# A change to a kernel

A Trainium2 kernel in Tile for eight cores. Each change is traced through the code before it is run; then its result is given, and at the end why.

## The inputs

From the reference program:

~~~python
D_MODEL = 1024
BATCH = 1
SEQ = 512
DEPTH = 1
PLE_DIM = 256
HEAD_DIM = 64
BRANCH_WIDTH = D_MODEL // 2
N_BRANCHES = 3
NSA_HEADS = BRANCH_WIDTH // HEAD_DIM
NSA_KV_GROUPS = 2
NSA_HPG = NSA_HEADS // NSA_KV_GROUPS
NSA_KV_WIDTH = NSA_KV_GROUPS * HEAD_DIM
NSA_GATE_WIDTH = 3 * NSA_HEADS
CMP_BLOCK = 32
CMP_STRIDE = 16
CMP_HIDDEN = 2 * HEAD_DIM
SEL_BLOCK = 64
SEL_TOPK = 16
WINDOW = 512
Q_BLOCK = 128
SG_GROUPS = 8
SG_CHUNK = 128
RWKV_HEADS = BRANCH_WIDTH // HEAD_DIM
DECAY_LORA = 64
AAA_LORA = 64
RK_SHIFT_WIDTH = 3 * BRANCH_WIDTH + DECAY_LORA + AAA_LORA
IN_SIZES = (BRANCH_WIDTH, 6 * NSA_KV_WIDTH, NSA_GATE_WIDTH, BRANCH_WIDTH,
            BRANCH_WIDTH, BRANCH_WIDTH, BRANCH_WIDTH,
            RK_SHIFT_WIDTH, BRANCH_WIDTH, N_BRANCHES * D_MODEL)
N_IN = 7 * BRANCH_WIDTH + 6 * NSA_KV_WIDTH + NSA_GATE_WIDTH + RK_SHIFT_WIDTH + N_BRANCHES * D_MODEL
NORM_EPS = 1e-6
LN_EPS = 1e-5
GN_EPS = 64e-5
MASK_NEG = -1e30
FORCE_BONUS = 1e4
~~~

The reference program's inputs, by name, type and shape, before any split over the cores:

~~~text
x: bfloat16 [1, 512, 1024]
p: bfloat16 [1, 1, 512, 256]
norm_g: bfloat16 [1, 1024]
w_in: bfloat16 [1, 1024, 9112]
cmp_w1: bfloat16 [1, 2, 32, 64, 128]
cmp_w2: bfloat16 [1, 2, 128, 64]
cmp_pe: bfloat16 [1, 2, 32, 64]
sg_ln_g: bfloat16 [1, 512]
sg_ln_b: bfloat16 [1, 512]
sg_w: bfloat16 [1, 8, 128, 128]
sg_b: bfloat16 [1, 8, 128]
rk_mu: bfloat16 [1, 1664]
rk_w0: bfloat16 [1, 512]
rk_w2: bfloat16 [1, 64, 512]
rk_a0: bfloat16 [1, 512]
rk_a2: bfloat16 [1, 64, 512]
rk_kk: bfloat16 [1, 8, 64]
rk_ka: bfloat16 [1, 8, 64]
rk_rk: bfloat16 [1, 8, 64]
rk_lnx_g: bfloat16 [1, 512]
rk_lnx_b: bfloat16 [1, 512]
w_branch: bfloat16 [1, 3, 512, 1024]
w_o: bfloat16 [1, 1024, 1024]
ple_norm_g: bfloat16 [1, 1024]
w_ple_gate: bfloat16 [1, 1024, 1024]
w_ple_proj: bfloat16 [1, 256, 1024]
final_norm_g: bfloat16 [1024]
~~~

## The kernel

This version passes the check below. Parts that the changes do not touch are left out, as marked.

~~~python
import concourse.bass as bass
from concourse import mybir
from concourse.replica_groups import get_cc_xor_peer_info
AF = mybir.ActivationFunctionType
ALU = mybir.AluOpType
AX = mybir.AxisListType
BF = mybir.dt.bfloat16
F32 = mybir.dt.float32
I8 = mybir.dt.int8
U8 = mybir.dt.uint8
GROUP = [list(range(8))]
E_OFF = 38.8
HALF_RATE = 0.5 * 0.6065306597126334
def input_shard_spec():
    ax = ("core_a", "core_b", "hbm")
    return {
        "sg_w": (None, ax, None, None),
        "sg_b": (None, ax, None),
        "rk_kk": (None, ax, None),
        "rk_ka": (None, ax, None),
        "rk_rk": (None, ax, None),
        "rk_w0": (None, ax),
# ... lines 23 to 31 left out
def kernel(tc, ins, outs):
    nc = tc.nc
    V, S, T, G = nc.vector, nc.scalar, nc.tensor, nc.gpsimd
    out = outs[0]
    W = ins["w_in"][0].rearrange("(a p) c -> p a c", p=128)
    with tc.sbuf_pool(name="sb", bufs=1) as sb, tc.sbuf_pool(name="rot", bufs=2) as rot, tc.psum_pool(name="ps", bufs=8) as pp:
# ... lines 38 to 41 left out
        def sbt(name, shape, dt=BF):
            if name in share:
                return sb.tile(shape, dt, name=name, tag=share[name])
            return sb.tile(shape, dt, name=name)
        cnt = [0]
        def ps(shape, dt=F32):
            cnt[0] += 1
            return pp.tile(shape, dt, name=f"ps{cnt[0]}", tag="ps")
# ... lines 50 to 66 left out
        NB = 9
        vinB = sbt("vinB", [NB, 128])
        mu = ins["rk_mu"][0]
        def dup(src):
            return src.unsqueeze(0).broadcast_to([2, 64]).unsqueeze(0)
        def row(r):
            return vinB[r:r + 1, :].rearrange("a (d c) -> a d c", d=2)
# ... lines 74 to 79 left out
        def wload(dst, off, idx=None):
            nc.sync.dma_start(dst, W[:, :, bass.ds(off + (pid if idx is None else idx) * 64, 64)])
        wA = sbt("wA", [128, 8, 128])
        nc.sync.dma_start(wA[:], W[:, :, 4888:5016])
# ... lines 84 to 90 left out
        nc.sync.dma_start(row(8), dup(ins["rk_rk"][0, 0]))
        nc.sync.dma_start(lw2[0:64], ins["rk_w2"][0].unsqueeze(1).broadcast_to([64, 2, 64]))
        nc.sync.dma_start(lw2[64:128], ins["rk_a2"][0].unsqueeze(1).broadcast_to([64, 2, 64]))
        wR = sbt("wR", [128, 8, 64])
        wload(wR[:], 3352)
# ... lines 96 to 134 left out
        nc.sync.dma_start(wPP[:], ins["w_ple_proj"][0].rearrange("(a p) c -> p a c", p=128))
        wB = [sbt(f"wB{n}", [128, 4, 1024]) for n in range(3)]
        wO = sbt("wO", [128, 8, 1024])
        def pieces(dst, src, n):
            v = src.rearrange("(r p) c -> p r c", p=128)
            return [nc.sync.dma_start(dst[:, r:r + 1, :], v[:, r:r + 1, :]) for r in range(n)]
        def wbload(n):
            return pieces(wB[n], ins["w_branch"][0, n], 4)
        wbload(1)
        late_loads = wbload(2) + pieces(wO, ins["w_o"][0], 8) + wbload(0)
# ... lines 145 to 147 left out
        def behind(dma, inst):
            info = mybir.DependencyInfo(mybir.DependencyClass.Sync, mybir.DependencyReason.DATA)
            tc.add_manual_dep(dma.ins, inst.ins.name, info, reason="bulk load behind the statistics exchange")
# ... lines 151 to 203 left out
        def warm_pe(n, width=512):
            pw = ps([128, 512])
            for _ in range(n):
                T.matmul(pw[:, 0:width], zeros[:, 0:128], zeros[:, 0:width], start=True, stop=True)
        warm_pe(8)
        junk = [[rot.tile([128, 512], BF, name=f"junk{i}{e}", tag=f"junk{e}") for e in range(2)] for i in range(4)]
        for i in range(4):
            S.activation(junk[i][0][:], x_sb[:, i, 0:512], AF.Square, accum_out=ssum[:, i:i + 1])
        def combine(g):
            q = slice(2 * g, 2 * g + 2)
            V.scalar_tensor_tensor(ssum[:, q], ssum[:, q], 1.0 / 1024, ssb[:, q], ALU.mult, ALU.add)
            G.tensor_tensor(rstd[:, q], ssum[:, q], nhalf[:, 0:2], ALU.pow)
        def diags(g):
            for i in (2 * g, 2 * g + 1):
                V.tensor_scalar(diag[:, i, :], ident[:], rstd[:, i:i + 1], None, ALU.mult)
# ... lines 219 to 224 left out
        for g in range(2):
            for kk in range(4):
# ... lines 227 to 233 left out
                if kk % 2 == 0:
                    V.tensor_tensor(dst, ph[:], normg[:, 2 * kk:2 * kk + 2].unsqueeze(2).broadcast_to([128, 2, 256]), ALU.mult)
                    if g == 0 and kk == 0:
                        diags(1)
                else:
                    for e in range(2):
                        S.activation(dst[:, e, :], ph[:, e, :], AF.Copy, scale=normg[:, 2 * kk + e:2 * kk + e + 1])
# ... lines 241 to 246 left out
        V.tensor_scalar(omu[:], vec[:, 0:4], -1.0, 1.0, ALU.mult, ALU.add)
        hb = sbt("hb", [128, 2], F32)
        V.tensor_scalar(hb[:], vec[:, 4:6], 0.5, None, ALU.mult)
        gs = sbt("gs", [128, 2], F32)
        V.tensor_scalar(gs[:, 0:1], vec[:, 7:8], 0.5, None, ALU.mult)
        V.tensor_scalar(gs[0:64, 1:2], vec[0:64, 7:8], 0.5, None, ALU.mult)
        V.tensor_scalar(gs[64:128, 1:2], vec[64:128, 7:8], -0.5, 1.0, ALU.mult, ALU.add)
        def proj(pj, w, parts, lo=0, hi=8):
            m = min(w.shape[2], 128)
            for a in range(lo, hi):
                for o in range(0, parts, m):
                    T.matmul(pj[o:o + m, :], w[:, a, :], hT[:, a, :], start=a == 0, stop=a == 7, skip_group_check=True)
        def mix_a(name, col, pj, parts):
            tmp = rot.tile([128, 520], BF, name=name + "_t", tag="mixt")
            V.memset(tmp[0:parts, 7:8], 0.0)
            S.activation(tmp[0:parts, 8:520], pj[0:parts, :], AF.Copy, scale=vec[0:parts, col:col + 1])
            return tmp
        def mix_b(name, col, pj, tmp, parts):
            res = sbt(name, [128, 512])
            V.scalar_tensor_tensor(res[0:parts, :], pj[0:parts, :], omu[0:parts, col:col + 1], tmp[0:parts, 7:519], ALU.mult, ALU.add)
            return res
        def mm(dst, lhs, rhs):
            T.matmul(dst, lhs, rhs, start=True, stop=True)
        def rowb(i):
            return rows[:, i, :].unsqueeze(1).broadcast_to([128, 4, 64])
        tht = sbt("tht", [128, 4, 195], F32)
        sil = sbt("sil", [128, 4, 192])
        tv = sbt("tv", [128, 4, 128])
        vx = sbt("vx", [128, 4, 2, 66])
        G.memset(vx[:, :, :, 64:66], 1.0)
        hsil = sbt("hsil", [128, 4, 64])
        mgr = sbt("mgr", [128, 8, 192])
        y0 = sbt("y0", [128, 4, 64])
        y1 = sbt("y1", [128, 4, 64])
        yr = [sbt(f"yr{n}", [128, 9, 64]) for n in range(3)]
        ysend = [sbt(f"ysend{n}", [128, 8, 64]) for n in range(3)]
        def send(n):
            with tc.collective(replica_groups=GROUP, shared_outs=[yr[n][:]], sems=1) as cc:
                (recv,) = cc.sems
                inc = cc.remote_dma_broadcast_einops(yr[n][0:64, 1:9, :], ysend[n][0:64], remote_sem=recv, rearrange="R p S f -> S p R f")
                inc += cc.remote_dma_broadcast_einops(yr[n][64:128, 0:8, :], ysend[n][64:128], remote_sem=recv, rearrange="R p S f -> S p R f")
                cc.wait_inc(recv, inc, acquire=[yr[n][:]])
        def turn(n, y):
            p = ps([128, 4, 128], BF)
            for i in range(4):
                for h in range(2):
                    T.transpose(p[h * 64:(h + 1) * 64, i, :], y[:, i, :], ident[:])
            S.copy(ysend[n][:].rearrange("p (a s) f -> p a (s f)", s=2), p[:])
        def bft(name):
            return sbt(name, [128, 8, 64])
        tl = {}
        mgv = mgr[:].rearrange("p r (m f) -> p (r m) f", m=3)
        def tail_x():
            pxo = ps([128, 8, 64], BF)
            for j in range(8):
                T.transpose(pxo[:, j, :], xo_in[:, j * 128:(j + 1) * 128], ident[0:64, 0:64])
            tl["xoT"] = bft("xoT")
            S.copy(tl["xoT"][:], pxo[:])
            ppt = ps([128, 4, 64], BF)
            for k in range(2):
                T.transpose(ppt[:, k, :], p_in[:, k * 128:(k + 1) * 128], ident[0:64, 0:64])
            T.transpose(ppt[:, 2, 0:8], vinC[:], ident[0:8, 0:8])
            tl["pT"] = sbt("pT", [128, 2, 64])
            V.tensor_copy(tl["pT"][:], ppt[:, 0:2, :])
            tl["vecC"] = sbt("vecC", [128, 8], F32)
            V.tensor_copy(tl["vecC"][:], ppt[:, 2, 0:8])
            ps2 = tl["pairsum"] = sbt("pairsum", [128, 2, 64], F32)
            for h in range(2):
                G.tensor_tensor(ps2[:, h, :], identf[:, 0:64], identf[:, 64:128], ALU.add)
        def tail_ple():
            ppp = ps([128, 512])
            for k in range(2):
                for h in range(2):
                    T.matmul(ppp[h * 64:(h + 1) * 64, :], tl["pT"][:, k, :], wPP[:, k, h * 512:(h + 1) * 512], start=k == 0, stop=k == 1, skip_group_check=True)
            tl["ple"] = sbt("ple", [128, 512])
            S.copy(tl["ple"][:], ppp[:])
        def pX_init():
            tl["pX"] = [ps([128, 4, 64]) for h in range(2)]
            for h in range(2):
                T.matmul(tl["pX"][h][:], twoI[:], tl["xoT"][:, 4 * h:4 * h + 4, :], start=True, stop=False, skip_group_check=True)
        def zmm(n, h):
            if h == 0 or n != 1:
                tl["z", n] = ps([128, 8, 64])
            for j in range(4 * h, 4 * h + 4):
                for r in range(4):
                    T.matmul(tl["z", n][:, j, :], wB[n][:, r, j * 128:(j + 1) * 128], yr[n][:, 2 * r + 1, :], start=r == 0, stop=r == 3)
        def zgate(n, h):
            if h == 0:
                tl["t", n] = bft(f"t{n}")
            q = slice(4 * h, 4 * h + 4)
            V.scalar_tensor_tensor(tl["t", n][:, q], mgv[:, 8 * n + 4 * h:8 * n + 4 * h + 4, :], 1.0, tl["z", n][:, q], ALU.add, ALU.mult)
        def omm(n, h, last=False):
            for j in range(8):
                for k in range(4 * h, 4 * h + 4):
                    T.matmul(tl["pX"][j // 4][:, j % 4, :], wO[:, k, j * 128:(j + 1) * 128], tl["t", n][:, k, :], start=False, stop=last and k == 7, skip_group_check=True)
        def background():
            stats = sbt("stats", [128, 4, 6], F32)
            gates = sbt("gates", [128, 4, 3], F32)
            mv_st = sbt("mv_st", [128, 4, 2], F32)
            st_all = sbt("st_all", [128, 8, 8], F32)
            def tok_evac(i, pt):
                V.bn_stats(stats[:, i, :], pt[:, 64:128])
                S.activation(tht[:, i, :], pt[:, 256:451], AF.Tanh, scale=0.5)
                V.bn_aggr(mv_st[:, i, :], stats[:, i, :])
                S.copy(tv[:, i, :], pt[:, 0:128])
                V.scalar_tensor_tensor(sil[:, i, :], tht[:, i, 0:192], 1.0, pt[:, 256:448], ALU.add, ALU.mult)
                return S.copy(vx[:, i, :, 0:64], pt[:, 128:256].rearrange("p (b f) -> p b f", b=2))
            prev = None
            for i in range(4):
                pt = ps([128, 452])
                for h in range(4):
                    for a in range(2 * h, 2 * h + 2):
                        T.matmul(pt[:, 0:451], hT[:, a, i * 128:(i + 1) * 128], wT[:, a, 0:451], start=a == 0, stop=a == 7)
                    if h == 1 and prev is not None:
                        tok_evac(i - 1, prev)
                    yield
                prev = pt
            ppe = ps([128, 32], BF)
            for v in range(2):
                T.transpose(ppe[v * 64:(v + 1) * 64, :], pe_in[:, v, :], ident[0:32, 0:32])
            pc = ps([128, 512])
            proj(pc, wC, 128, 0, 2)
            yield
            proj(pc, wC, 128, 2, 4)
            ev = tok_evac(3, prev)
            for d in late_loads:
                behind(d, ev)
            ms_loc = sbt("ms_loc", [128, 4], F32)
            G.tensor_tensor(ms_loc[:], mv_st[:, :, 0], mv_st[:, :, 0], ALU.mult)
            G.tensor_tensor(mv_st[:, :, 1], mv_st[:, :, 1], ms_loc[:], ALU.add)
            with tc.collective(replica_groups=GROUP, shared_outs=[st_all[:]], sems=1) as cc:
                (recv,) = cc.sems
                inc = cc.remote_dma_broadcast_einops(st_all[:], mv_st[:].rearrange("p a b -> p (a b)"), remote_sem=recv, repeat="R p f -> S p R f")
                cc.wait_inc(recv, inc, acquire=[st_all[:]])
            V.tensor_scalar(hsil[:], sil[:, :, 128:192], 0.5, None, ALU.mult)
            usg = sbt("usg", [128, 4, 64])
            V.scalar_tensor_tensor(usg[:], tv[:, :, 0:64], 0.5, sil[:, :, 64:128], ALU.mult, ALU.mult)
            V.tensor_scalar(gates[:], tht[:, :, 192:195], 0.25, 0.25, ALU.mult, ALU.add)
            peT = sbt("peT", [128, 2, 16])
            V.tensor_copy(peT[:].rearrange("p a b -> p (a b)"), ppe[:])
            yield
            proj(pc, wC, 128, 4, 6)
            yield
            proj(pc, wC, 128, 6, 8)
            yield
            sgm_w = sbt("sgm_w", [128, 128])
            G.affine_select(sgm_w[:], sgw[:], [[-1, 128]], ALU.is_ge, 0.0, base=0, channel_multiplier=1)
            pk = ps([128, 512])
            proj(pk, wS, 128, 0, 2)
            yield
            proj(pk, wS, 128, 2, 4)
            yield
            kcv = sbt("kcv", [128, 32, 16])
            S.copy(kcv[:].rearrange("p a b -> p (a b)"), pc[:])
            kpe = sbt("kpe", [128, 2, 32, 16])
            for o in range(2):
                V.tensor_tensor(kpe[:, o], kcv[:], peT[:, o, :].unsqueeze(1).broadcast_to([128, 32, 16]), ALU.add)
            proj(pk, wS, 128, 4, 6)
            yield
            proj(pk, wS, 128, 6, 8)
            pwt = ps([128, 130], BF)
            T.transpose(pwt[:, 0:128], sgm_w[:], ident[:])
            T.transpose(pwt[:, 128:129], sgb_in[:], ident[0:1, 0:1])
            yield
            phs = [ps([128, 32]) for v in range(2)]
            for l in range(16):
                for v in range(2):
                    lo, hi = v * 64, (v + 1) * 64
                    T.matmul(phs[v][:, 0:31], w1[lo:hi, l, :], kpe[lo:hi, 0, 0:31, l], start=l == 0, stop=False, skip_group_check=True)
            sgwT = sbt("sgwT", [128, 128])
            S.copy(sgwT[:], pwt[:, 0:128])
            sgb = sbt("sgb", [128, 1], F32)
            V.tensor_copy(sgb[:], pwt[:, 128:129])
# ... lines 420 to 431 left out
            def score(b, i):
                lo, hi = b * 64, (b + 1) * 64
                n = (i + 1) * 128
                sc = sc_t[b, i] = ps([128, 512])
                T.matmul(sc[:, 0:n], qT[lo:hi, i * 128:(i + 1) * 128], kT[lo:hi, 0:n], start=True, stop=False, skip_group_check=True)
                T.matmul(sc[:, n - 128:n], ident[:], mask_neg[:], start=False, stop=True, skip_group_check=True)
            def smax(b, i):
                V.reduce_max(mx[:, b, i:i + 1], sc_t[b, i][:, 0:(i + 1) * 128], axis=AX.X)
                V.tensor_scalar(nmx[:, b, i:i + 1], mx[:, b, i:i + 1], -0.125, None, ALU.mult)
            def expo(b, i):
                n = (i + 1) * 128
                pr = pr_t[b, i] = rot.tile([128, 512], BF, name=f"pr{b}{i}", tag="pr")
                S.activation(pr[:, 0:n], sc_t[b, i][:, 0:n], AF.Exp, bias=nmx[:, b, i:i + 1], scale=0.125)
            def trans(b, i):
                ptr = ps([128, 4, 128], BF)
                for k in range(i + 1):
                    T.transpose(ptr[:, k, :], pr_t[b, i][:, k * 128:(k + 1) * 128], ident[:])
                prT = prT_t[b, i] = rot.tile([128, 4, 128], BF, name=f"prT{b}{i}", tag="prT")
                if (b + i) % 2 == 0 or (b, i) == (1, 0):
                    S.copy(prT[:, 0:i + 1, :], ptr[:, 0:i + 1, :])
                else:
                    V.tensor_copy(prT[:, 0:i + 1, :], ptr[:, 0:i + 1, :])
            def av(b, i):
                if pos[b] is None or (b, i) == (1, 0):
                    pos[b] = ps([128, 4, 66])
                for k in range(i + 1):
                    T.matmul(pos[b][:, i, 0:65], prT_t[b, i][:, k, :], vx[:, k, b, 0:65], start=k == 0, stop=k == i)
            mg = sbt("mg", [128, 8, 3, 64])
            pms = {}
            def mg_mm(m, h):
                if h == 0:
                    pms[m] = ps([128, 512])
                for a in range(4 * h, 4 * h + 4):
                    T.matmul(pms[m][:], wM[:, a, m * 128:(m + 1) * 128], hT[:, a, :], start=a == 0, stop=a == 7)
            def mg_ev(m):
                S.activation(mg[:, :, m, :], pms[m][:].rearrange("p (s f) -> p s f", s=8), AF.Tanh, scale=0.5)
            gsil = sbt("gsil", [128, 4, 64])
            G.tensor_tensor(gsil[:], sil[:, :, 0:64], gates[:, :, 2:3].broadcast_to([128, 4, 64]), ALU.mult)
            vn = sbt("vn", [128, 4, 64])
            mean = sbt("mean", [128, 4], F32)
            srs = sbt("srs", [128, 4], F32)
            def sg_stats():
                sums = sbt("sums", [128, 4, 2], F32)
                V.tensor_reduce(sums[:].rearrange("p a b -> p (a b)"), st_all[:].rearrange("p r f -> p f r"), axis=AX.X, op=ALU.add)
                var = sbt("var", [128, 4], F32)
                V.tensor_scalar(mean[:], sums[:, :, 0], 0.125, None, ALU.mult)
                mm2 = sbt("mm2", [128, 4], F32)
                V.tensor_tensor(mm2[:], mean[:], mean[:], ALU.mult)
                V.scalar_tensor_tensor(var[:], sums[:, :, 1], 0.125, mm2[:], ALU.mult, ALU.subtract)
                V.tensor_scalar(var[:], var[:], 0.0, 1e-5, ALU.max, ALU.add)
                G.tensor_tensor(srs[:], var[:], nhalf[:, 0:4], ALU.pow)
            def sg_norm():
                for i in range(4):
                    V.tensor_scalar(vn[:, i, :], tv[:, i, 64:128], mean[:, i:i + 1], srs[:, i:i + 1], ALU.subtract, ALU.mult)
                V.tensor_tensor(vn[:], vn[:], rowb(0), ALU.mult)
                V.tensor_tensor(vn[:], vn[:], rowb(1), ALU.add)
            hids = []
            def cmp_a():
                for v in range(2):
                    hth = sbt(f"hth{v}", [128, 31], F32)
                    S.activation(hth[:], phs[v][:, 0:31], AF.Tanh, scale=0.5)
                    hh = sbt(f"hh{v}", [128, 31], F32)
                    V.scalar_tensor_tensor(hh[:], hth[:], 1.0, phs[v][:, 0:31], ALU.add, ALU.mult)
                    hid = sbt(f"hid{v}", [128, 31])
                    V.tensor_scalar(hid[:], hh[:], 0.5, None, ALU.mult)
                    hids.append(hid)
            kv = {}
            def cmp_b():
                pkc = ps([64, 128])
                mm(pkc[:, 0:31], w2c[:, 0, :], hids[0][:])
                mm(pkc[0:31, 64:128], hids[1][:], w2c[:, 1, :])
                kcmp = kv["k"] = sbt("kcmp", [64, 31])
                V.tensor_copy(kcmp[:], pkc[:, 0:31])
                vcmp = kv["v"] = sbt("vcmp", [31, 64])
                V.tensor_copy(vcmp[:], pkc[0:31, 64:128])
            rsum = sbt("rsum", [128, 3, 4], F32)
            def cmp_c():
                psc = ps([128, 4, 32])
                for i in range(4):
                    mm(psc[:, i, 0:31], qT[0:64, i * 128:(i + 1) * 128], kv["k"][:])
                scm = sbt("scm", [128, 4, 31], F32)
                V.tensor_tensor(scm[:], psc[:, :, 0:31], cmp_neg[:, :, 0:31], ALU.add)
                cmx = sbt("cmx", [128, 4], F32)
                V.reduce_max(cmx[:], scm[:], axis=AX.X)
                V.tensor_tensor(scm[:], scm[:], cmx[:].unsqueeze(2).broadcast_to([128, 4, 31]), ALU.subtract)
                pcx = kv["p"] = sbt("pcx", [128, 4, 31], F32)
                S.activation(pcx[:], scm[:], AF.Exp, scale=0.125)
            def cmp_d():
                V.reduce_sum(rsum[:, 0, :], kv["p"][:], axis=AX.X)
                pcb = kv["pb"] = sbt("pcb", [128, 4, 31])
                G.tensor_tensor(pcb[:], kv["p"][:], cmp_ok[:, :, 0:31], ALU.mult)
            def cmp_e():
                pct = ps([31, 4, 128], BF)
                for i in range(4):
                    T.transpose(pct[:, i, :], kv["pb"][:, i, :], ident[:])
                pcT = kv["pT"] = sbt("pcT", [31, 4, 128])
                S.copy(pcT[:], pct[:])
            def cmp_f():
                poc = kv["o"] = ps([128, 4, 64])
                for i in range(4):
                    mm(poc[:, i, :], kv["pT"][:, i, :], kv["v"][:])
            def sg_out():
                pmx = kv["mx"] = ps([128, 4, 64])
                mm(pmx[:], sgwT[:], vn[:])
            def sg_out2():
                V.scalar_tensor_tensor(y1[:], kv["mx"][:], sgb[:], usg[:], ALU.add, ALU.mult)
            oc = sbt("oc", [128, 4, 64])
            rinv = sbt("rinv", [128, 3, 4], F32)
            o0 = sbt("o0", [128, 2, 4, 64])
            def rb(b):
                return rinv[:, b, :].unsqueeze(2).broadcast_to([128, 4, 64])
            def cmp_g():
                V.reciprocal(rinv[:, 0, :], rsum[:, 0, :])
                V.reciprocal(rinv[:, 1, :], pos[0][:, :, 64])
                V.tensor_tensor(rinv[:, 0:2, :], rinv[:, 0:2, :], gates[:, :, 0:2].rearrange("p a b -> p b a"), ALU.mult)
                V.tensor_tensor(oc[:], kv["o"][:], rb(0), ALU.mult)
            def sel_out():
                V.tensor_tensor(o0[:, 0], pos[0][:, :, 0:64], rb(1), ALU.mult)
                V.tensor_tensor(oc[:], oc[:], o0[:, 0], ALU.add)
                V.tensor_tensor(o0[:, 0], oc[:], sil[:, :, 0:64], ALU.mult)
            def win_out(lo, hi):
                q = slice(lo, hi)
                V.reciprocal(rinv[:, 2, q], pos[1][:, q, 64])
                for i in range(lo, hi):
                    V.scalar_tensor_tensor(o0[:, 1, i], pos[1][:, i, 0:64], rinv[:, 2, i:i + 1], gsil[:, i, :], ALU.mult, ALU.mult)
                V.tensor_tensor(y0[:, q], o0[:, 0, q], o0[:, 1, q], ALU.add)
            def turn0(lo, hi):
                if lo > 0:
                    kv["t"] = ps([128, 4, 128], BF)
                p = kv["t"]
                for i in range(lo, hi):
                    for h in range(2):
                        T.transpose(p[h * 64:(h + 1) * 64, i, :], y0[:, i, :], ident[:])
                o = ysend[0][:].rearrange("p (a s) f -> p a (s f)", s=2)
                V.tensor_copy(o[:, lo:hi], p[:, lo:hi])
            order = [(b, 3 - i) for b in range(2) for i in range(4)]
            def send_mg():
                mg_ev(2)
                with tc.collective(replica_groups=GROUP, shared_outs=[mgr[:]], sems=1) as cc:
                    (recv,) = cc.sems
                    inc = cc.remote_dma_broadcast_einops(mgr[:], mg[:].rearrange("p s m f -> p s (m f)"), remote_sem=recv, rearrange="R p S f -> S p R f")
                    cc.wait_inc(recv, inc, acquire=[mgr[:]])
            def MG(m, h):
                return lambda: mg_mm(m, h)
            extra = {0: [MG(0, 0), cmp_a, sg_stats], 1: [MG(0, 1), cmp_b, sg_norm], 2: [MG(1, 0), lambda: mg_ev(0), sg_out, cmp_c],
                     3: [MG(1, 1), sg_out2, cmp_d], 4: [MG(2, 0), lambda: mg_ev(1), lambda: turn(1, y1), lambda: send(1), cmp_e], 5: [MG(2, 1), send_mg, cmp_f],
                     6: [tail_x], 7: [tail_ple, cmp_g, sel_out], 8: [lambda: zmm(1, 0), lambda: zmm(1, 1)],
                     9: [lambda: zmm(2, 0), lambda: win_out(1, 4), lambda: zgate(1, 0), lambda: zgate(2, 0)],
                     10: [lambda: turn0(1, 4), lambda: win_out(0, 1), lambda: zmm(2, 1), lambda: turn0(0, 1)]}
            for t in range(11):
                if t == 1:
                    smax(*order[0])
                if t < 8:
                    score(*order[t])
                    if t > 0:
                        smax(*order[t])
                if 0 <= t - 1 < 8:
                    expo(*order[t - 1])
                if 0 <= t - 2 < 8:
                    trans(*order[t - 2])
                for f in extra[t][:t < 10]:
                    f()
                if 0 <= t - 3 < 8:
                    av(*order[t - 3])
                for f in extra[t][t < 10:]:
                    f()
                yield
            send(0)
            pX_init()
            for h in range(2):
                q = slice(4 * h, 4 * h + 4)
                if h == 1:
                    zgate(1, 1)
                    zgate(2, 1)
                V.tensor_tensor(tl["t", 1][:, q], tl["t", 1][:, q], tl["t", 2][:, q], ALU.add)
                omm(1, h)
            yield
        bgen = background()
        def bg(n=1):
            for _ in range(n):
                next(bgen, None)
        pj = ps([128, 512])
        proj(pj, wA, 128)
        tmp = mix_a("mA", 0, pj, 128)
        mA = mix_b("mA", 0, pj, tmp, 128)
        pj = ps([128, 512])
        proj(pj, wK, 128)
        thl = sbt("thl", [64, 512])
        S.activation(thl[:], mA[0:64, :], AF.Tanh)
        tmp = mix_a("mK", 1, pj, 128)
        mK = mix_b("mK", 1, pj, tmp, 128)
        pW = ps([128, 512])
        mm(pW[:], lw2[0:64].rearrange("p d c -> p (d c)"), thl[:])
        pA = ps([128, 512])
        mm(pA[:], lw2[64:128].rearrange("p d c -> p (d c)"), mA[64:128, :])
        thw = sbt("thw", [128, 512], F32)
        S.activation(thw[:], pW[:], AF.Tanh, bias=hb[:, 0:1], scale=0.5)
        tha = sbt("tha", [128, 512])
        S.activation(tha[:], pA[:], AF.Tanh, bias=hb[:, 1:2], scale=0.5)
        pjV = ps([128, 512])
        proj(pjV, wV, 128)
        ksq = sbt("ksq", [64, 512])
        S.activation(ksq[:], mK[0:64, :], AF.Square, scale=vec[0:64, 6:7])
        pn = ps([128, 4])
        for c in range(4):
            mm(pn[:, c:c + 1], ksq[:, c * 128:(c + 1) * 128], ones[0:64, 0:1])
        cs = sbt("cs", [128, 4, 128], F32)
        e3 = sbt("e3", [128, 4, 128])
        eT = sbt("eT", [64, 4], F32)
        def scan(c):
            V.tensor_tensor_scan(cs[:, c, :], onesf[:], thw[:, c * 128:(c + 1) * 128], 0.0, ALU.add, ALU.add)
        def exps(g):
            q = slice(2 * g, 2 * g + 2)
            S.activation(e3[:, q], cs[:, q], AF.Exp, bias=cst[:, 1:2], scale=HALF_RATE)
            S.activation(e2[:, q, 2:130], cs[:, q], AF.Exp, bias=cst[:, 0:1], scale=-HALF_RATE)
        Kk = sbt("Kk", [128, 512])
        V.tensor_scalar(Kk[:], mK[:], vec[:, 6:7], None, ALU.mult)
        scan(0)
        scan(1)
        exps(0)
        n2 = sbt("n2", [128, 4], F32)
        V.tensor_scalar(n2[:], pn[:], 1e-24, None, ALU.max)
        V.reciprocal(n2[:], n2[:])
        pjR = ps([128, 512])
        proj(pjR, wR, 128, 0, 4)
        pnb = ps([64, 512])
        for c in range(4):
            mm(pnb[:, c * 128:(c + 1) * 128], n2[:, c:c + 1].broadcast_to([128, 64]), identf[:])
        proj(pjR, wR, 128, 4, 8)
        scan(2)
        scan(3)
        exps(1)
        Gm = sbt("Gm", [128, 512])
        V.tensor_scalar(Gm[:], tha[:], gs[:, 0:1], gs[:, 1:2], ALU.mult, ALU.add)
        KN = sbt("KN", [128, 512])
        G.tensor_copy(KN[64:128, :], mK[64:128, :])
        V.scalar_tensor_tensor(KN[0:64, :], mK[0:64, :], -1.0, pnb[:], ALU.mult, ALU.mult)
        Fm = sbt("Fm", [128, 512])
        V.tensor_tensor(Fm[:], Gm[:], KN[:], ALU.mult)
        BK = sbt("BK", [128, 4, 128])
        AR = sbt("AR", [128, 4, 2, 128])
        F4 = Fm[:].rearrange("p (c t) -> p c t", c=4)
        K4 = Kk[:].rearrange("p (c t) -> p c t", c=4)
        for g in range(2):
            q = slice(2 * g, 2 * g + 2)
            V.tensor_tensor(BK[:, q], F4[:, q], e3[:, q], ALU.mult)
            V.tensor_tensor(AR[:, q, 0, :], K4[:, q], e2[:, q, 1:129], ALU.mult)
        S.activation(eT[:], cs[0:64, :, 127], AF.Exp, scale=-HALF_RATE)
        tmpV = mix_a("mV", 3, pjV, 64)
        tmpR = mix_a("mR", 2, pjR, 128)
        def gt(name, w=128):
            return [sbt(f"{name}{g}", [128, 2, w]) for g in range(2)]
        RHS, Loff, LakT, A1T, A2T, A3T, TT = (gt(n) for n in ("RHS", "Loff", "LakT", "A1T", "A2T", "A3T", "TT"))
        L8, X0, X1, X2, WU, N4T = (gt(n) for n in ("L8", "X0", "X1", "X2", "WU", "N4T"))
        L2 = [sbt(f"L2{g}", [128, 2, 2, 128]) for g in range(2)]
        L4 = [sbt(f"L4{g}", [128, 2, 2, 128]) for g in range(2)]
        N1, N2 = {}, {}
        BKT = sbt("BKT", [128, 4, 128])
        VT = sbt("VT", [128, 4, 64])
        Lraw = gt("Lraw")
        Lakraw = gt("Lakraw")
        idb2 = ident[:].unsqueeze(1).broadcast_to([128, 2, 128])
        mu8 = masks[:].bitcast(U8)
        GR = range(2)
        def front(g):
# ... lines 697 to 700 left out
            for c in range(2):
                mm(pL[:, 1, c, :], AR[0:64, 2 * g + c, 0, :], BK[0:64, 2 * g + c, :])
            V.copy_predicated(LTd[:, q], mu8[:, 0, :].unsqueeze(1).broadcast_to([128, 2, 128]), pL[:, 0])
            V.copy_predicated(Ld[:, q], mu8[:, 1, :].unsqueeze(1).broadcast_to([128, 2, 128]), pL[:, 1])
            S.copy(Lraw[g][:], pL[:, 1])
            G.tensor_tensor(A1T[g][:], LTd[:, q], idb2, ALU.add)
            for c in range(2):
                G.affine_select(Loff[g][:, c, :], Lraw[g][:, c, :], [[-16, 8], [0, 16]], ALU.is_ge, 0.0, base=-16, channel_multiplier=1)
        def s1(g):
            p = ps([128, 2, 2, 128])
            for c in range(2):
                cc = 2 * g + c
                mm(p[:, 0, c, :], LTd[:, cc, :], Ld[:, cc, :])
                mm(p[:, 1, c, :], Ld[:, cc, :], LTd[:, cc, :])
            S.copy(L2[g][:], p[:])
        def s2(g):
            p = ps([128, 2, 2, 128])
            for c in range(2):
                mm(p[:, 0, c, :], L2[g][:, 1, c, :], L2[g][:, 0, c, :])
                mm(p[:, 1, c, :], L2[g][:, 0, c, :], L2[g][:, 1, c, :])
            S.copy(L4[g][:], p[:])
            p = ps([128, 2, 128])
            for c in range(2):
                mm(p[:, c, :], L2[g][:, 0, c, :], A1T[g][:, c, :])
            V.tensor_tensor(A2T[g][:], p[:], A1T[g][:], ALU.add)
        def s3(g):
            p = ps([128, 2, 2, 128])
            for c in range(2):
                mm(p[:, 0, c, :], L4[g][:, 1, c, :], L4[g][:, 0, c, :])
                mm(p[:, 1, c, :], L4[g][:, 0, c, :], A2T[g][:, c, :])
            S.copy(L8[g][:], p[:, 0])
            V.tensor_tensor(A3T[g][:], p[:, 1], A2T[g][:], ALU.add)
        def s4(g):
            p = ps([128, 2, 128])
            for c in range(2):
                mm(p[:, c, :], L8[g][:, c, :], A3T[g][:, c, :])
            V.tensor_tensor(TT[g][:], p[:], A3T[g][:], ALU.add)
        def s5(g):
            p = ps([128, 2, 2, 128])
            for c in range(2):
                mm(p[:, 0, c, :], TT[g][:, c, :], Loff[g][:, c, :])
                mm(p[:, 1, c, :], Loff[g][:, c, :], TT[g][:, c, :])
            N1[g] = sbt(f"N1{g}", [128, 2, 2, 128])
            S.copy(N1[g][:], p[:])
            p = ps([128, 2, 128])
            for c in range(2):
                mm(p[:, c, :], TT[g][:, c, :], RHS[g][:, c, :])
            V.tensor_copy(X0[g][:], p[:])
        def s6(g):
            p = ps([128, 2, 2, 128])
            for c in range(2):
                mm(p[:, 0, c, :], N1[g][:, 1, c, :], N1[g][:, 0, c, :])
                mm(p[:, 1, c, :], N1[g][:, 0, c, :], N1[g][:, 1, c, :])
            N2[g] = sbt(f"N2{g}", [128, 2, 2, 128])
            S.copy(N2[g][:], p[:])
            p = ps([128, 2, 128])
            for c in range(2):
                mm(p[:, c, :], N1[g][:, 1, c, :], X0[g][:, c, :])
            V.tensor_tensor(X1[g][:], p[:], X0[g][:], ALU.add)
        def s7(g):
            p = ps([128, 2, 2, 128])
            for c in range(2):
                mm(p[:, 0, c, :], N2[g][:, 0, c, :], N2[g][:, 1, c, :])
                mm(p[:, 1, c, :], N2[g][:, 1, c, :], X1[g][:, c, :])
            S.copy(N4T[g][:], p[:, 0])
            V.tensor_tensor(X2[g][:], p[:, 1], X1[g][:], ALU.add)
        def s8(g):
            p = ps([128, 2, 128])
            for c in range(2):
                mm(p[:, c, :], N4T[g][:, c, :], X2[g][:, c, :])
            V.tensor_tensor(WU[g][:], p[:], X2[g][:], ALU.add)
# ... lines 772 to 775 left out
        def bonus_0():
            G.tensor_scalar(rkk[64:128, :], Fm[64:128, :], vec[64:128, 8:9], None, ALU.mult)
            G.tensor_tensor(rkk[64:128, :], rkk[64:128, :], mR[64:128, :], ALU.mult)
        def bonus_a():
            pbo = ps([128, 4])
            for c in range(4):
                mm(pbo[:, c:c + 1], rkk[64:128, c * 128:(c + 1) * 128], ones[64:128, 0:1])
            V.tensor_copy(bon[:], pbo[:])
        def bonus_b():
            G.tensor_tensor(ymul[:], hsil[:], rowb(2), ALU.mult)
            G.tensor_tensor(yadd[:], VT[:], bon[:].unsqueeze(2).broadcast_to([128, 4, 64]), ALU.mult)
            G.tensor_tensor(yadd[:], yadd[:], rowb(3), ALU.add)
            G.tensor_tensor(yadd[:], yadd[:], hsil[:], ALU.mult)
        bg(3)
        for g in GR:
            front(g)
        bg(3)
        for g in GR:
            s1(g)
        mV = mix_b("mV", 3, pjV, tmpV, 64)
        qT = sbt("qT", [128, 512])
        S.copy(qT[64:128, :], pjV[64:128, :])
        S.copy(qT[0:64, :], pjV[64:128, :])
        pbt = ps([128, 4, 128], BF)
        for c in range(4):
            T.transpose(pbt[:, c, :], BK[:, c, :], ident[:])
        bg(3)
        for g in GR:
            s2(g)
        mR = mix_b("mR", 2, pjR, tmpR, 128)
        S.copy(BKT[:], pbt[:])
        pav = ps([128, 2, 4, 64], BF)
        for c in range(4):
            T.transpose(pav[:, 0, c, :], AR[0:64, c, 0, :], ident[0:64, 0:64])
            T.transpose(pav[:, 1, c, :], mV[0:64, c * 128:(c + 1) * 128], ident[0:64, 0:64])
        for g in GR:
            pak = ps([128, 2, 128])
            for c in range(2):
                mm(pak[:, c, :], BK[64:128, 2 * g + c, :], AR[64:128, 2 * g + c, 0, :])
            S.copy(Lakraw[g][:], pak[:])
            G.affine_select(LakT[g][:], Lakraw[g][:], [[0, 2], [1, 128]], ALU.is_gt, 0.0, base=0, channel_multiplier=-1)
        bonus_0()
        bg(3)
        for g in GR:
            s3(g)
        V.tensor_copy(VT[:], pav[:, 1])
        for g in GR:
            V.tensor_copy(RHS[g][:, :, 0:64], pav[:, 0, 2 * g:2 * g + 2, :])
        V.tensor_tensor(AR[:, :, 1, :], mR[:].rearrange("p (c t) -> p c t", c=4), e2[:, :, 2:130], ALU.mult)
        bg(3)
        for g in GR:
            s4(g)
        for g in GR:
            plv = ps([128, 2, 64])
            for c in range(2):
                mm(plv[:, c, :], LakT[g][:, c, :], VT[:, 2 * g + c, :])
            S.copy(RHS[g][:, :, 64:128], plv[:])
        bg(3)
        for g in GR:
            s5(g)
        MrbT, MrkT, Mraw = gt("MrbT"), gt("MrkT"), [sbt(f"Mraw{g}", [128, 2, 2, 128]) for g in range(2)]
        bg(3)
        for g in GR:
            s6(g)
        for g in GR:
            for h in range(2):
                prm = ps([128, 2, 128])
                for c in range(2):
                    mm(prm[:, c, :], BK[h * 64:(h + 1) * 64, 2 * g + c, :], AR[h * 64:(h + 1) * 64, 2 * g + c, 1, :])
                S.copy(Mraw[g][:, h], prm[:])
            G.affine_select(MrbT[g][:], Mraw[g][:, 0], [[0, 2], [1, 128]], ALU.is_ge, 0.0, base=0, channel_multiplier=-1)
            G.affine_select(MrkT[g][:], Mraw[g][:, 1], [[0, 2], [1, 128]], ALU.is_ge, 0.0, base=0, channel_multiplier=-1)
        for g in GR:
            s7(g)
        bonus_a()
        bonus_b()
        bg(3)
        for g in GR:
            s8(g)
        bg(3)
        pC = ps([64, 4, 64])
        T.matmul(pC[:], zeros[:, 0:64], zeros[:, 0:256], start=True, stop=False, skip_group_check=True)
        pY = ps([128, 4, 64])
        T.matmul(pY[:], zeros[:, 0:128], zeros[:, 0:256], start=True, stop=False, skip_group_check=True)
        for c in range(4):
            T.matmul(pY[:, c, :], MrkT[c // 2][:, c % 2, :], VT[:, c, :], start=False, stop=False, skip_group_check=True)
        for c in range(3):
            T.matmul(pC[:, c, :], BKT[:, c, 64:128], VT[:, c, :], start=False, stop=False, skip_group_check=True)
        GT = sbt("GT", [64, 4, 64], F32)
        RwT = [sbt(f"RwT{g}", [64, 2, 128]) for g in GR]
        idf64 = identf[0:64, 0:64].unsqueeze(1)
        for g in GR:
            n = 2 - g
            pGR = ps([64, 512])
            pG = pGR[:, 0:128].rearrange("p (a b) -> p a b", a=2)
            pRw = pGR[:, 256:512].rearrange("p (a b) -> p a b", a=2)
            for c in range(n):
                mm(pG[:, c, :], WU[g][:, c, 0:64], BKT[:, 2 * g + c, 0:64])
            for c in range(n):
                T.matmul(pC[:, 2 * g + c, :], BKT[:, 2 * g + c, 0:64], WU[g][:, c, 64:128], start=False, stop=g == 0 and c == 0, skip_group_check=True)
            V.tensor_tensor(GT[:, 2 * g:2 * g + n, :], pG[:, 0:n, :], idf64.broadcast_to([64, n, 64]), ALU.add)
            for c in range(2):
                mm(pRw[:, c, :], WU[g][:, c, 0:64], MrbT[g][:, c, :])
            V.tensor_tensor(RwT[g][:], pRw, AR[0:64, 2 * g:2 * g + 2, 1, :], ALU.add)
            for c in range(2):
                T.matmul(pY[:, 2 * g + c, :], MrbT[g][:, c, :], WU[g][:, c, 64:128], start=False, stop=g == 0 and c == 0, skip_group_check=True)
        Stf = sbt("Stf", [64, 4, 64], F32)
        Stb = sbt("Stb", [64, 4, 64])
        yst = sbt("yst", [128, 4, 6], F32)
        ymv = sbt("ymv", [128, 4, 2], F32)
        yve = sbt("yve", [128, 4], F32)
        yrs = sbt("yrs", [128, 4], F32)
        yn = sbt("yn", [128, 4, 64], F32)
        y2 = sbt("y2", [128, 4, 64])
        def state(c):
            if c > 0:
                T.matmul(pC[:, c, :], GT[:, c, :], Stf[:, c, :], start=False, stop=True, skip_group_check=True)
            S.activation(Stf[:, c + 1, :], pC[:, c, :], AF.Copy, scale=eT[:, c:c + 1])
            S.activation(Stb[:, c + 1, :], pC[:, c, :], AF.Copy, scale=eT[:, c:c + 1])
        def out_mm(c):
            T.matmul(pY[:, c, :], RwT[c // 2][:, c % 2, :], Stb[:, c, :], start=False, stop=True, skip_group_check=True)
        def norm_a():
            for c in range(4):
                V.bn_stats(yst[:, c, :], pY[:, c, :])
            for c in range(4):
                V.bn_aggr(ymv[:, c, :], yst[:, c, :])
            V.tensor_scalar(yve[:], ymv[:, :, 1], 64e-5, None, ALU.add)
            G.tensor_tensor(yrs[:], yve[:], nhalf[:, 0:4], ALU.pow)
            V.tensor_tensor(yn[:], pY[:], ymv[:, :, 0:1].broadcast_to([128, 4, 64]), ALU.subtract)
        def norm_b():
            V.tensor_tensor(yn[:], yn[:], yrs[:].unsqueeze(2).broadcast_to([128, 4, 64]), ALU.mult)
            G.tensor_tensor(yn[:], yn[:], ymul[:], ALU.mult)
            G.tensor_tensor(y2[:], yn[:], yadd[:], ALU.add)
        state(0)
        bg(1)
        state(1)
        out_mm(1)
        bg(1)
        state(2)
        out_mm(2)
        bg(1)
        out_mm(3)
        norm_a()
        bg(1)
        norm_b()
        bg(1)
        turn(2, y2)
        send(2)
        bg(60)
        HJ = [slice(4 * h, 4 * h + 4) for h in range(2)]
        def vb(lo):
            return tl["vecC"][:, lo:lo + 4].unsqueeze(2).broadcast_to([128, 4, 64])
        ple, pX = tl["ple"], tl["pX"]
        for h in range(2):
            zmm(0, h)
            zgate(0, h)
        omm(0, 0)
        omm(0, 1, last=True)
        x1g, sq1, x1b = bft("x1g"), bft("sq1"), bft("x1b")
        for h in range(2):
            V.tensor_tensor(x1g[:, HJ[h]], pX[h][:], vb(4 * h), ALU.mult)
            S.activation(sq1[:, HJ[h]], pX[h][:], AF.Square)
        pg = ps([128, 512])
        ps1 = ps([128, 2])
        def gmm(k):
            for h in range(2):
                T.matmul(pg[h * 64:(h + 1) * 64, :], x1g[:, k, :], wG[k // 4][:, k % 4, h * 512:(h + 1) * 512], start=k == 0, stop=k == 7, skip_group_check=True)
        for k in range(4):
            gmm(k)
        for j in range(8):
            for h in range(2):
                T.matmul(ps1[h * 64:(h + 1) * 64, 0:1], sq1[:, j, :], ones[:, 0:1], start=j == 0, stop=j == 7, skip_group_check=True)
        v1 = sbt("v1", [128, 1], F32)
        V.tensor_scalar(v1[:], ps1[:, 0:1], 4.0 / 1024, 16e-6, ALU.mult, ALU.add)
        r1 = sbt("r1", [128, 1], F32)
        G.tensor_tensor(r1[:], v1[:], nhalf[:, 0:1], ALU.pow)
        S.copy(x1b[:, HJ[0]], pX[0][:])
        V.tensor_copy(x1b[:, HJ[1]], pX[1][:])
        for k in range(4, 8):
            gmm(k)
        pxT = ps([128, 512], BF)
        for j in range(8):
            h = j // 4
            T.transpose(pxT[h * 64:(h + 1) * 64, (j % 4) * 128:(j % 4 + 1) * 128], x1b[:, j, :], ident[:])
        tg, ug, X2, Xp, X2g, fin = (sbt(n, [128, 512]) for n in ("tg", "ug", "X2t", "Xp", "X2g", "fin"))
        ssx = sbt("ssx", [128, 2], F32)
        HC = [slice(256 * h, 256 * h + 256) for h in range(2)]
        for h in range(2):
            S.activation(tg[:, HC[h]], pg[:, HC[h]], AF.Tanh, scale=r1[:])
            V.tensor_tensor(Xp[:, HC[h]], pxT[:, HC[h]], ple[:, HC[h]], ALU.add)
        for h in range(2):
            V.tensor_tensor(ug[:, HC[h]], tg[:, HC[h]], ple[:, HC[h]], ALU.mult)
        for h in range(2):
            V.tensor_tensor(X2[:, HC[h]], Xp[:, HC[h]], ug[:, HC[h]], ALU.add)
            sqo = sq1[:].rearrange("p a b -> p (a b)")[:, HC[h]]
            if h == 0:
                S.activation(sqo, X2[:, HC[h]], AF.Square, accum_out=ssx[:, h:h + 1])
            else:
                V.tensor_tensor_reduce(sqo, X2[:, HC[h]], X2[:, HC[h]], 1.0, 0.0, ALU.mult, ALU.add, ssx[:, h:h + 1])
        ps2 = ps([128, 2])
        for h in range(2):
            T.matmul(ps2[:, 0:1], tl["pairsum"][:].rearrange("p a b -> p (a b)"), ssx[:, h:h + 1], start=h == 0, stop=h == 1)
        v2 = sbt("v2", [128, 1], F32)
        V.tensor_tensor(X2g[:], X2[:], g3[:], ALU.mult)
        V.tensor_scalar(v2[:], ps2[:, 0:1], 1.0 / 1024, 4e-6, ALU.mult, ALU.add)
        r2 = sbt("r2", [128, 1], F32)
        G.tensor_tensor(r2[:], v2[:], nhalf[:, 0:1], ALU.pow)
        V.tensor_scalar(fin[:], X2g[:], r2[:], None, ALU.mult)
        ms.__exit__(None, None, None)
        allf = hT
        with tc.collective(replica_groups=GROUP, shared_outs=[allf[:]], sems=1) as cc:
            (recv,) = cc.sems
            for arm in tc.SwitchCoreId([mybir.EngineType.Pool], n=128):
                rank = arm.logical % 8
                to = get_cc_xor_peer_info(arm.logical, rank, node_id_4=arm.node_id_4)
                cc.remote_dma(allf[:, rank, :], fin[:], remote_sem=recv, pid=to.peer_pid, routing_id=to.peer_routing_id, dma_engine_mask=to.peer_dma_mask)
                if rank == 0:
                    total = sum(get_cc_xor_peer_info(arm.logical + r, r, node_id_4=arm.node_id_4).peer_dma_mask.bit_count() for r in range(8))
                    cc.wait_inc(recv, total, acquire=[allf[:]])
        ov = out[0].rearrange("(r t) (h c) -> h t r c", t=64, h=2)
        for h in range(2):
            nc.sync.dma_start(ov[h], allf[h * 64:(h + 1) * 64])
~~~

## The check

Each version is built for the chip and then run in the instruction-level simulator with its race detector on. The run must end, and the outputs must be finite and agree with the reference within bounds. A version can fail by a data race, a semaphore race, a deadlock, NaN or inf, wrong values, a read of memory that it has not written, or a refusal by the build. The simulator fills memory that was never written with NaN and refuses most reads of bytes that still belong to an earlier tile. Tile gives a tile its slot at its first write; tiles of one tag take their slots in the order in which the code first writes them, while other ready work may be reordered; a deadlock over slots is found when the kernel is built.

## Change 1, to the kernel above

~~~diff
--- before.py
+++ after.py
@@ -326,15 +326,17 @@
                 T.matmul(tl["pX"][h][:], twoI[:], tl["xoT"][:, 4 * h:4 * h + 4, :], start=True, stop=False, skip_group_check=True)
         def zmm(n, h):
             if h == 0 or n != 1:
-                tl["z", n] = ps([128, 8, 64])
+                tl["z", n, h] = ps([128, 8, 64])
+            else:
+                tl["z", n, 1] = tl["z", n, 0]
             for j in range(4 * h, 4 * h + 4):
                 for r in range(4):
-                    T.matmul(tl["z", n][:, j, :], wB[n][:, r, j * 128:(j + 1) * 128], yr[n][:, 2 * r + 1, :], start=r == 0, stop=r == 3)
+                    T.matmul(tl["z", n, h][:, j, :], wB[n][:, r, j * 128:(j + 1) * 128], yr[n][:, 2 * r + 1, :], start=r == 0, stop=r == 3)
         def zgate(n, h):
             if h == 0:
                 tl["t", n] = bft(f"t{n}")
             q = slice(4 * h, 4 * h + 4)
-            V.scalar_tensor_tensor(tl["t", n][:, q], mgv[:, 8 * n + 4 * h:8 * n + 4 * h + 4, :], 1.0, tl["z", n][:, q], ALU.add, ALU.mult)
+            V.scalar_tensor_tensor(tl["t", n][:, q], mgv[:, 8 * n + 4 * h:8 * n + 4 * h + 4, :], 1.0, tl["z", n, h][:, q], ALU.add, ALU.mult)
         def omm(n, h, last=False):
             for j in range(8):
                 for k in range(4 * h, 4 * h + 4):
@@ -575,9 +577,9 @@
                 return lambda: mg_mm(m, h)
             extra = {0: [MG(0, 0), cmp_a, sg_stats], 1: [MG(0, 1), cmp_b, sg_norm], 2: [MG(1, 0), lambda: mg_ev(0), sg_out, cmp_c],
                      3: [MG(1, 1), sg_out2, cmp_d], 4: [MG(2, 0), lambda: mg_ev(1), lambda: turn(1, y1), lambda: send(1), cmp_e], 5: [MG(2, 1), send_mg, cmp_f],
-                     6: [tail_x], 7: [tail_ple, cmp_g, sel_out], 8: [lambda: zmm(1, 0), lambda: zmm(1, 1)],
-                     9: [lambda: zmm(2, 0), lambda: win_out(1, 4), lambda: zgate(1, 0), lambda: zgate(2, 0)],
-                     10: [lambda: turn0(1, 4), lambda: win_out(0, 1), lambda: zmm(2, 1), lambda: turn0(0, 1)]}
+                     6: [tail_x], 7: [tail_ple, cmp_g, sel_out], 8: [lambda: zmm(1, 0)],
+                     9: [lambda: zmm(1, 1), lambda: win_out(1, 4)],
+                     10: [lambda: zmm(2, 0), lambda: turn0(1, 4), lambda: win_out(0, 1), lambda: zgate(1, 0), lambda: zmm(2, 1), lambda: turn0(0, 1)]}
             for t in range(11):
                 if t == 1:
                     smax(*order[0])
@@ -589,11 +591,11 @@
                     expo(*order[t - 1])
                 if 0 <= t - 2 < 8:
                     trans(*order[t - 2])
-                for f in extra[t][:t < 10]:
+                for f in extra[t][:t < 9]:
                     f()
                 if 0 <= t - 3 < 8:
                     av(*order[t - 3])
-                for f in extra[t][t < 10:]:
+                for f in extra[t][t < 9:]:
                     f()
                 yield
             send(0)
@@ -602,7 +604,7 @@
                 q = slice(4 * h, 4 * h + 4)
                 if h == 1:
                     zgate(1, 1)
-                    zgate(2, 1)
+                zgate(2, h)
                 V.tensor_tensor(tl["t", 1][:, q], tl["t", 1][:, q], tl["t", 2][:, q], ALU.add)
                 omm(1, h)
             yield
@@ -873,9 +875,9 @@
                 mm(pG[:, c, :], WU[g][:, c, 0:64], BKT[:, 2 * g + c, 0:64])
             for c in range(n):
                 T.matmul(pC[:, 2 * g + c, :], BKT[:, 2 * g + c, 0:64], WU[g][:, c, 64:128], start=False, stop=g == 0 and c == 0, skip_group_check=True)
+            for c in range(2):
+                mm(pRw[:, c, :], WU[g][:, c, 0:64], MrbT[g][:, c, :])
             V.tensor_tensor(GT[:, 2 * g:2 * g + n, :], pG[:, 0:n, :], idf64.broadcast_to([64, n, 64]), ALU.add)
-            for c in range(2):
-                mm(pRw[:, c, :], WU[g][:, c, 0:64], MrbT[g][:, c, :])
             V.tensor_tensor(RwT[g][:], pRw, AR[0:64, 2 * g:2 * g + 2, 1, :], ALU.add)
             for c in range(2):
                 T.matmul(pY[:, 2 * g + c, :], MrbT[g][:, c, :], WU[g][:, c, 64:128], start=False, stop=g == 0 and c == 0, skip_group_check=True)
@@ -918,7 +920,7 @@
         norm_a()
         bg(1)
         norm_b()
-        bg(1)
+        bg(2)
         turn(2, y2)
         send(2)
         bg(60)
~~~

### Trace

1. The hunks in order.
   - `zmm` keys its PSUM tile as `tl["z", n, h]`. For n=1, h=1 the key aliases h=0. Tag "ps", 8 slots.
   - `zgate` reads `tl["z", n, h][:, q]`.
   - `extra[8..10]` is rearranged. `zmm(1, 1)` goes to t=9, `zmm(2, 0)` and `zgate(1, 0)` go to t=10, and `zgate(2, 0)` leaves the table.
   - The slices become `[:t < 9]` and `[t < 9:]`.
   - The last loop of `background` calls `zgate(2, h)` for both h.
   - The two `pRw` matmuls move ahead of the `GT` add. They share bank `pGR`.
   - `bg(1)` becomes `bg(2)` before `turn(2, y2)`.

2. The slices. `t < 9` is a bool used as an index. For t=0..8, `[:1]` runs before `av` and `[1:]` after it, as before. At t=9, `[:0]` runs nothing before `av` and everything after; t=10 is unchanged. Does each function still run once? t=8 runs `zmm(1, 0)` and then `av(1,2)`. t=9 runs `trans(1,0)`, `av(1,1)`, `zmm(1, 1)`, `win_out(1, 4)`. t=10 runs `av(1,0)` and then its six entries. Nothing is lost or doubled.

3. `win_out(1, 4)` reads `pos[1][:, 1:4]`. Those columns are written by `av(1,3)` at t=7, `av(1,2)` at t=8 and `av(1,1)` at t=9, which stands ahead of it. At t=10 `av(1,0)` takes a new tile by `(b, i) == (1, 0)` and writes column 0. `win_out(0, 1)` reads only column 0 of that tile. Both reads have writers in the code before them.

4. The keys. Is some key read that was never set?
   - `zgate(1, 0)`: set at t=8.
   - `zgate(1, 1)`: set by the else branch at t=9, the same tile.
   - `zgate(2, 0)` and `zgate(2, 1)`: two tiles, both set at t=10.
   - `zgate(0, h)`: `zmm(0, h)` stands right ahead of it.

   The tile for (2,0) has j=0..3 written and q=0:4 read; (2,1) has j=4..7 written and q=4:8 read. The unwritten halves are not read. The old single name would have lost tile (2,0) with the later gate; the three-part key keeps it.

5. `tl["t", 1]` is created by `zgate(1, 0)` at t=10. `tl["t", 2]` is created by `zgate(2, 0)` at h=0 of the last loop. At h=0 the add reads t1[0:4] and t2[0:4], both written. At h=1 `zgate(1, 1)` and `zgate(2, 1)` write 4:8 before the add. `omm(1, h)` then reads k=4h..4h+3 of t1. Each read follows its write, and Tile places the semaphores from these accesses. Whether `t1` or `t2` has a shared tag is set in lines left out (38 to 41), so no claim is made there.

6. Bank contents for n=1. `[128, 8, 64]` F32 is 2048 bytes, one bank. Each j runs r=0..3 with start at r=0 and finishes before the next j. The Trainium skill's PSUM page says `first_mm` clears bits over the bank, not data, so closed groups keep their sums. The second half at t=9 touches finished values only by their bits. The gate at t=10 comes after both halves in the code, so it does not interleave with a PE write to that bank.

7. Is `yr[2]` received in the code before `zmm(2, 0)` reads it? Printed yields before the hidden lines 420 to 431: 16 + 1 + 1 + 1 + 1 + 1 + 1 + 1 + 1 = 24. The main body makes nine `bg(3)` = 27 resumes, then five single resumes up to 32, now 33. Resume 25 enters the `phs` part. With no hidden yield it ends at t=0, so resume 33 ends at t=8; hidden yields only make it smaller. Thus t=9 and t=10 run under `bg(60)`, after `send(2)`. `zmm(2, 0)` at t=10 is behind it. `zmm(1, 0)` at t=8 needs `yr[1]` from `send(1)` at t=4, also earlier.

8. Can the extra resume before `turn(2, y2)` make the cores wait on each other? The TensorE may now stand at `zmm(1, 0)`, waiting on `yr[1]`, ahead of the transposes of `turn(2)`. `yr[1]` depends on every core's `send(1)`, whose inputs `y1`, `turn(1, y1)` stand before those matmuls on every core. No core's `send(1)` needs another's `send(2)`. The chain ends. Should the resume land on t=5, `send_mg` merely moves before `send(2)` on all cores alike.

9. Slots of "ps" at the fullest new place. After `norm_a`, `pC` and `pY` have no more readers. At t=8: sc of (1,0) (freed by `expo`), ptr (freed by the copy in `trans`), pos[1], z1: 4. `turn(2)` adds one, freed by its own copy. t=9: ptr, pos[1], z1: 3, and pos[1] is let go by `win_out(1, 4)`. t=10: z1, new pos[1], z(2,0), kv["t"], z(2,1): 5. `pX_init` takes two more: 7 even if nothing has been freed, and the new pos[1] and kv["t"] have their last reads earlier. Then `zgate(2, 0)` frees z(2,0), `zgate(1, 1)` z1 and `zgate(2, 1)` z(2,1), all before `zmm(0, 0)` in the code. `pX` plus two z0 tiles makes 4. The limit of 8 is not reached.

10. Does a wait cross between PE and VectorE at t=10? VectorE order: copy of `turn0(1, 4)`, `win_out(0, 1)`, `zgate(1, 0)`, copy of `turn0(0, 1)`. PE order: `av`, `zmm(2, 0)`, `turn0(1, 4)`, `zmm(2, 1)`, `turn0(0, 1)`. `zgate(1, 0)` needs z1 (PE done at t=9) and `mgr`, sent at t=5. PE's `turn0(0, 1)` needs `y0[:, 0]` from `win_out(0, 1)`, ahead of the gate. In the last loop `omm(1, 0)` needs the add, which needs z(2,0), earlier on PE. No cycle appears.

11. The `pRw` move. `pG` uses columns 0:128 and `pRw` 256:512 of the same bank, partitions 0 to 63. The PE writes of `pRw` now precede the VectorE read of `pG`. Does the start flag of `pRw` spoil `pG`? It clears bits only; every `pG` group is one start-and-stop matmul that never accumulates again. For g=0, n=2 and columns 0:128 are written and read; for g=1, n=1 and 0:64 is written and read. `WU` and `MrbT` exist before the loop. PE writes no longer alternate with a VectorE read in this bank: all five or six uses are PE first, then two VectorE reads.

12. Operands: `scalar_tensor_tensor` still has one PSUM input (`z`) and one SBUF input (`mgv`), which respects the one-PSUM-input rule of the Trainium skill's PSUM page. No GpSimd instruction gains a PSUM operand, and no new SBUF tile is added.

13. Weighing. No fault was followed to a failure. The riskiest new access is the late read of z(2,0) by `zgate(2, h)` after `zmm(2, 1)`; `tl["z", n, h] = ps([128, 8, 64])` gives each half its own live tile and closes it. What remains open is the unseen tag sharing of `t1` and `t2`, whose first writes move later. The forecast is that the version passes.

Verdict before the run: it passes the check (chance of passing: 88 in 100).

### Result

The version passed the check.

## Why change 1 passed

A near version read memory that it had not written, or went out of bounds:

~~~text
concourse.bass_interp.WorkerFailure: Worker process crashed during simulation: 1 (exit code 1), 2 (exit code 1), 3 (exit code 1), 4 (exit code 1), 5 (exit code 1), 6 (exit code 1), 7 (exit code 1), 8 (exit code 1)
Worker 1 raised RuntimeError: Attempt to read data for psum tensor ps104_1386 (id: 104) accessed memory that's potentially conflicting with
- ps71_1039 (line 49, id: 71)
- ps77_1089 (line 49, id: 77)
~~~

From that version to this one:

~~~diff
--- before.py
+++ after.py
@@ -327,13 +327,15 @@
         def zmm(n, h):
             if h == 0 or n != 1:
-                tl["z", n] = ps([128, 8, 64])
+                tl["z", n, h] = ps([128, 8, 64])
+            else:
+                tl["z", n, 1] = tl["z", n, 0]
             for j in range(4 * h, 4 * h + 4):
                 for r in range(4):
-                    T.matmul(tl["z", n][:, j, :], wB[n][:, r, j * 128:(j + 1) * 128], yr[n][:, 2 * r + 1, :], start=r == 0, stop=r == 3)
+                    T.matmul(tl["z", n, h][:, j, :], wB[n][:, r, j * 128:(j + 1) * 128], yr[n][:, 2 * r + 1, :], start=r == 0, stop=r == 3)
         def zgate(n, h):
             if h == 0:
                 tl["t", n] = bft(f"t{n}")
             q = slice(4 * h, 4 * h + 4)
-            V.scalar_tensor_tensor(tl["t", n][:, q], mgv[:, 8 * n + 4 * h:8 * n + 4 * h + 4, :], 1.0, tl["z", n][:, q], ALU.add, ALU.mult)
+            V.scalar_tensor_tensor(tl["t", n][:, q], mgv[:, 8 * n + 4 * h:8 * n + 4 * h + 4, :], 1.0, tl["z", n, h][:, q], ALU.add, ALU.mult)
         def omm(n, h, last=False):
             for j in range(8):
~~~

The risk is that `zgate(2, 0)` moved behind `zmm(2, 1)`. For n=2 every `zmm` call takes a fresh tile: `if h == 0 or n != 1:`. The first call writes j=0..3 of its tile and the second writes j=4..7 of another. The gate of half 0 reads `[:, q]` with q = 0:4, so it must still reach the first tile when it runs in the last loop. `tl["z", n, h] = ps([128, 8, 64])` keeps both under separate keys. For n=1 the two halves share one tile, and `tl["z", n, 1] = tl["z", n, 0]` gives half 1 that same tile.

The near version differs only in these lines. With `tl["z", n]`, `zmm(2, 1)` rebinds the name, and `zgate(2, 0)` then reads columns 0:4 of the second tile, which no matmul wrote. Likely that tile is `ps104_1386`: the message names neither the gate nor `tl["z", 2]`, but it reports a PSUM read of bytes that still belong to `ps71_1039` and `ps77_1089`. The rule is the check's own: most reads of bytes that still belong to an earlier tile are refused. Before the change the single name was safe because `zgate(2, 0)` stood at t=9 and `zmm(2, 1)` at t=10.

On a chip. No chip run of this version is shown, and a pass in the simulator leaves that open.

The trace in hindsight. The forecast was right. Step 4 decided it: two tiles for n=2, each gate reading the half its own `zmm` wrote, and "The old single name would have lost tile (2,0)", which the near run bears out. Recounted: 24 printed yields, 27 resumes from nine `bg(3)`, then 33 in place of 32; five z, pos and `kv["t"]` tiles at t=10, seven with `pX`.



Step 5 and step 13 left the tags of `t1` and `t2` open, since `share` is in left-out lines; the pass shows that they cause no deadlock over slots when the kernel is built. Step 7 holds whatever the left-out lines 420 to 431 yield, because a hidden yield only makes the t reached by resume 33 smaller. Step 8 left open where the extra resume lands; the pass shows no hang in the simulator.

To carry over. When a change delays a consumer past a later call that allocates under the same Python name, check which tile the name holds at the read and whether the columns read were written in that tile.
